# Sparse-attention phase: new spread of the interleaved dense projection over the attention steps, earlier weight loads and splits, and filler matmuls at the start

A Trainium2 kernel in raw Bass, reviewed for correctness before it was run.

## The reference

~~~python
import math
import jax, jax.numpy as jnp
from jax import lax
import numpy as np
D_MODEL = 1024
BATCH = 1
SEQ = 512
DEPTH = 2
CHUNK = 64
N_META = 16
D_FF = 2816
N_BRANCH = 3
BRANCH_W = 512
RW_HEADS = 8
RW_HEAD = 64
RW_LORA_W = 64
RW_LORA_A = 64
RW_LORA_G = 128
RW_COLS = 3 * BRANCH_W + RW_LORA_W + RW_LORA_A + RW_LORA_G
RW_GN_EPS = 64e-5
ML_HEADS = 4
ML_HEAD = 128
ML_CONV = 4
ML_CHUNK = 64
ML_COLS = 4 * BRANCH_W + 2 * ML_HEADS
DSA_HEADS = 8
DSA_HEAD = 64
DSA_LATENT = 128
IDX_HEADS = 8
IDX_HEAD = 64
TOPK_MAX = 256
QBLOCK = 128
DSA_COLS = BRANCH_W + DSA_LATENT + IDX_HEADS * IDX_HEAD + IDX_HEAD + IDX_HEADS
GATE_COLS = N_BRANCH * D_MODEL
N_IN = RW_COLS + ML_COLS + DSA_COLS + GATE_COLS
NORM_EPS = 1e-6
kernel_name = "hybrid_rwkv7_mlstm_dsa_macaron_encoder"
def _split(x, sizes):
    return jnp.split(x, np.cumsum(sizes)[:-1].tolist(), axis=-1)
def _chunk_ids(t_len):
    pos = jnp.arange(t_len)
    return jnp.where(pos < N_META, 0, 1 + (pos - N_META) // CHUNK)
def _rms_norm(x, g):
    xf = x.astype(jnp.float32)
    y = xf * lax.rsqrt(jnp.mean(xf * xf, axis=-1, keepdims=True) + NORM_EPS)
    return (y * g.astype(jnp.float32)).astype(x.dtype)
def _swiglu(x, w_in, w_out):
    gate, up = jnp.split(x @ w_in, 2, axis=-1)
    return (jax.nn.silu(gate) * up) @ w_out
def _causal_dwconv(x, w, b):
    k_w, c = w.shape
    y = lax.conv_general_dilated(x, w[:, None, :].astype(x.dtype), window_strides=(1,),
                                 padding=[(k_w - 1, 0)], dimension_numbers=("NWC", "WIO", "NWC"),
                                 feature_group_count=c)
    return y + b
def _rwkv7_scan(r, w, k, v, kh, a):
    b, _, h, n = r.shape
    def step(s, xs):
        r_t, w_t, k_t, v_t, kh_t, a_t = xs
        sk = jnp.einsum("bhvk,bhk->bhv", s, kh_t)
        s = (s * w_t[:, :, None, :] - sk[..., None] * (a_t * kh_t)[:, :, None, :]
             + v_t[..., None] * k_t[:, :, None, :])
        return s, jnp.einsum("bhvk,bhk->bhv", s, r_t)
    xs = tuple(jnp.moveaxis(t, 1, 0) for t in (r, w, k, v, kh, a))
    _, y = lax.scan(step, jnp.zeros((b, h, n, n), jnp.float32), xs)
    return jnp.moveaxis(y, 0, 1)
def _rwkv7_mixer(p, mu, w0, w_up, a0, a_up, g_up, k_k, k_a, r_k, gn_gain, gn_bias):
    bsz, t_len, _ = p.shape
    f32 = jnp.float32
    prev = jnp.pad(p, ((0, 0), (1, 0), (0, 0)))[:, :-1]
    p = p + (prev - p) * mu
    r, k, v, w_lo, a_lo, g_lo = _split(p, (BRANCH_W, BRANCH_W, BRANCH_W, RW_LORA_W, RW_LORA_A, RW_LORA_G))
    d = (w0 + jnp.tanh(w_lo) @ w_up).astype(f32)
    decay = jnp.exp(-math.exp(-0.5) * jax.nn.sigmoid(d))
    a = jax.nn.sigmoid(a0 + a_lo @ a_up)
    gate = jax.nn.sigmoid(g_lo) @ g_up
    def heads(t):
        return t.astype(f32).reshape(bsz, t_len, RW_HEADS, RW_HEAD)
    kappa = heads(k * k_k)
    kh = kappa / jnp.maximum(jnp.sqrt(jnp.sum(kappa * kappa, axis=-1, keepdims=True)), 1e-12)
    k = k * (1.0 + (a - 1.0) * k_a)
    r_h, k_h, v_h, a_h = heads(r), heads(k), heads(v), heads(a)
    w_h = decay.reshape(bsz, t_len, RW_HEADS, RW_HEAD)
    y = _rwkv7_scan(r_h, w_h, k_h, v_h, kh, a_h)
    mean = jnp.mean(y, axis=-1, keepdims=True)
    var = jnp.mean((y - mean) ** 2, axis=-1, keepdims=True)
    y = (y - mean) * lax.rsqrt(var + RW_GN_EPS)
    y = y * gn_gain.astype(f32).reshape(RW_HEADS, RW_HEAD) + gn_bias.astype(f32).reshape(RW_HEADS, RW_HEAD)
    y = y + jnp.sum(r_h * k_h * r_k.astype(f32), axis=-1, keepdims=True) * v_h
    return (y.reshape(bsz, t_len, BRANCH_W) * gate.astype(f32)).astype(p.dtype)
def _mlstm_mixer(p, conv_w, conv_b, i_bias, f_bias, norm_gain):
    bsz, t_len, _ = p.shape
    f32 = jnp.float32
    qk, v, o, ig, fg = _split(p, (2 * BRANCH_W, BRANCH_W, BRANCH_W, ML_HEADS, ML_HEADS))
    qk = jax.nn.silu(_causal_dwconv(qk, conv_w, conv_b))
    q, k = jnp.split(qk, 2, axis=-1)
    nc = -(-t_len // ML_CHUNK)
    pad = nc * ML_CHUNK - t_len
    def to_chunks(t):
        t = jnp.pad(t.astype(f32), [(0, 0), (0, pad)] + [(0, 0)] * (t.ndim - 2))
        t = t.reshape((bsz, nc, ML_CHUNK) + t.shape[2:])
        return jnp.transpose(t, (1, 0, 3, 2) + tuple(range(4, t.ndim)))
    hd = (bsz, t_len, ML_HEADS, ML_HEAD)
    q_c = to_chunks(q.reshape(hd))
    k_c = to_chunks(k.reshape(hd)) * ML_HEAD ** -0.5
    v_c = to_chunks(v.reshape(hd))
    ig_c = to_chunks(ig + i_bias)
    lf_c = jax.nn.log_sigmoid(to_chunks(fg + f_bias))
    tril = jnp.tril(jnp.ones((ML_CHUNK, ML_CHUNK), bool))
    def step(carry, xs):
        c_st, n_st, m_st = carry
        q_t, k_t, v_t, i_t, lf_t = xs
        b = jnp.cumsum(lf_t, axis=-1)
        g_tot = b[..., -1]
        log_d = jnp.where(tril, b[..., :, None] - b[..., None, :] + i_t[..., None, :], -jnp.inf)
        m_j = jnp.maximum(b + m_st[..., None], jnp.max(log_d, axis=-1))
        s = jnp.einsum("bhjd,bhsd->bhjs", q_t, k_t) * jnp.exp(log_d - m_j[..., None])
        inter = jnp.exp(b + m_st[..., None] - m_j)
        num = jnp.einsum("bhjs,bhsd->bhjd", s, v_t) + inter[..., None] * jnp.einsum("bhvk,bhjk->bhjv", c_st, q_t)
        den = jnp.sum(s, axis=-1) + inter * jnp.einsum("bhk,bhjk->bhj", n_st, q_t)
        h = num / jnp.maximum(jnp.abs(den), jnp.exp(-m_j))[..., None]
        w_log = g_tot[..., None] - b + i_t
        m_new = jnp.maximum(g_tot + m_st, jnp.max(w_log, axis=-1))
        wgt = jnp.exp(w_log - m_new[..., None])
        dec = jnp.exp(g_tot + m_st - m_new)
        c_st = dec[..., None, None] * c_st + jnp.einsum("bhsv,bhsk->bhvk", wgt[..., None] * v_t, k_t)
        n_st = dec[..., None] * n_st + jnp.einsum("bhs,bhsk->bhk", wgt, k_t)
        return (c_st, n_st, m_new), h
    init = (jnp.zeros((bsz, ML_HEADS, ML_HEAD, ML_HEAD), f32),
            jnp.zeros((bsz, ML_HEADS, ML_HEAD), f32),
            jnp.zeros((bsz, ML_HEADS), f32))
    _, h = lax.scan(step, init, (q_c, k_c, v_c, ig_c, lf_c))
    h = jnp.transpose(h, (1, 0, 3, 2, 4)).reshape(bsz, nc * ML_CHUNK, ML_HEADS, ML_HEAD)[:, :t_len]
    h = h * lax.rsqrt(jnp.mean(h * h, axis=-1, keepdims=True) + NORM_EPS)
    h = h.reshape(bsz, t_len, BRANCH_W) * norm_gain.astype(f32)
    return (jax.nn.sigmoid(o.astype(f32)) * h).astype(p.dtype)
def _dsa_mixer(p, kv_norm, w_uk, w_uv, top_k):
    bsz, t_len, _ = p.shape
    f32 = jnp.float32
    q, c_kv, q_idx, k_idx, w_idx = _split(p, (BRANCH_W, DSA_LATENT, IDX_HEADS * IDX_HEAD, IDX_HEAD, IDX_HEADS))
    c_kv = _rms_norm(c_kv, kv_norm)
    q = q.reshape(bsz, t_len, DSA_HEADS, DSA_HEAD)
    q_lat = jnp.einsum("bthd,hdc->bthc", q, w_uk) * DSA_HEAD ** -0.5
    q_idx = q_idx.reshape(bsz, t_len, IDX_HEADS, IDX_HEAD)
    w_idx = w_idx * (IDX_HEADS * IDX_HEAD) ** -0.5
    cid = _chunk_ids(t_len)
    nb = -(-t_len // QBLOCK)
    pad = nb * QBLOCK - t_len
    def blocks(t):
        t = jnp.pad(t, [(0, 0), (0, pad)] + [(0, 0)] * (t.ndim - 2))
        return jnp.moveaxis(t.reshape((bsz, nb, QBLOCK) + t.shape[2:]), 1, 0)
    q_cid = jnp.pad(cid, (0, pad), mode="edge").reshape(nb, QBLOCK)
    def attend(args):
        ql, qi, wi, qc = args
        s = jnp.einsum("bqhd,bkd->bqhk", qi, k_idx)
        score = jnp.einsum("bqhk,bqh->bqk", jax.nn.relu(s), wi).astype(f32)
        allowed = cid[None, :] <= qc[:, None]
        score = jnp.where(allowed[None], score, -jnp.inf)
        top_s, top_i = lax.top_k(score, top_k)
        valid = jnp.isfinite(top_s)
        kv = jax.vmap(lambda c, i: c[i])(c_kv, top_i)
        logits = jnp.einsum("bqhc,bqkc->bqhk", ql, kv).astype(f32)
        logits = jnp.where(valid[:, :, None, :], logits, -jnp.inf)
        prob = jax.nn.softmax(logits, axis=-1).astype(kv.dtype)
        return jnp.einsum("bqhk,bqkc->bqhc", prob, kv)
    o = lax.map(attend, (blocks(q_lat), blocks(q_idx), blocks(w_idx), q_cid))
    o = jnp.moveaxis(o, 0, 1).reshape(bsz, nb * QBLOCK, DSA_HEADS, DSA_LATENT)[:, :t_len]
    y = jnp.einsum("bthc,hcd->bthd", o, w_uv)
    return y.reshape(bsz, t_len, BRANCH_W)
def setup_inputs(seed: int = 0) -> dict:
    key = jax.random.key(seed)
    ks = iter(jax.random.split(key, 32))
    f32 = jnp.float32
    def nrm(shape, scale):
        return jax.random.normal(next(ks), shape, f32) * scale
    return {
        "x": nrm((BATCH, SEQ, D_MODEL), 1.0),
        "meta_tokens": nrm((N_META, D_MODEL), 1.0),
        "norm_gain": 1.0 + nrm((DEPTH, 6, D_MODEL), 0.02),
        "ffn_w_in": nrm((DEPTH, 2, D_MODEL, 2 * D_FF), D_MODEL ** -0.5),
        "ffn_w_out": nrm((DEPTH, 2, D_FF, D_MODEL), D_FF ** -0.5),
        "w_in": nrm((DEPTH, D_MODEL, N_IN), D_MODEL ** -0.5),
        "rw_mu": jax.random.uniform(next(ks), (DEPTH, RW_COLS), f32),
        "rw_w0": jnp.linspace(-6.5, -1.5, BRANCH_W, dtype=f32) + nrm((DEPTH, BRANCH_W), 0.1),
        "rw_w_up": nrm((DEPTH, RW_LORA_W, BRANCH_W), RW_LORA_W ** -0.5),
        "rw_a0": nrm((DEPTH, BRANCH_W), 0.1),
        "rw_a_up": nrm((DEPTH, RW_LORA_A, BRANCH_W), RW_LORA_A ** -0.5),
        "rw_g_up": nrm((DEPTH, RW_LORA_G, BRANCH_W), RW_LORA_G ** -0.5),
        "rw_k_k": 0.85 + nrm((DEPTH, BRANCH_W), 0.02),
        "rw_k_a": 1.0 + nrm((DEPTH, BRANCH_W), 0.02),
        "rw_r_k": nrm((DEPTH, RW_HEADS, RW_HEAD), 0.1),
        "rw_gn_gain": 1.0 + nrm((DEPTH, BRANCH_W), 0.02),
        "rw_gn_bias": nrm((DEPTH, BRANCH_W), 0.02),
        "ml_conv_w": nrm((DEPTH, ML_CONV, 2 * BRANCH_W), ML_CONV ** -0.5),
        "ml_conv_b": nrm((DEPTH, 2 * BRANCH_W), 0.02),
        "ml_i_bias": nrm((DEPTH, ML_HEADS), 0.1),
        "ml_f_bias": jnp.linspace(3.0, 6.0, ML_HEADS, dtype=f32) + nrm((DEPTH, ML_HEADS), 0.1),
        "ml_norm_gain": 1.0 + nrm((DEPTH, BRANCH_W), 0.02),
        "dsa_kv_norm": 1.0 + nrm((DEPTH, DSA_LATENT), 0.02),
        "dsa_w_uk": nrm((DEPTH, DSA_HEADS, DSA_HEAD, DSA_LATENT), DSA_HEAD ** -0.5),
        "dsa_w_uv": nrm((DEPTH, DSA_HEADS, DSA_LATENT, DSA_HEAD), DSA_LATENT ** -0.5),
        "w_branch": nrm((DEPTH, N_BRANCH, BRANCH_W, D_MODEL), BRANCH_W ** -0.5),
        "w_out": nrm((DEPTH, D_MODEL, D_MODEL), D_MODEL ** -0.5),
    }
def reference(x, meta_tokens, norm_gain, ffn_w_in, ffn_w_out, w_in, rw_mu, rw_w0, rw_w_up, rw_a0,
              rw_a_up, rw_g_up, rw_k_k, rw_k_a, rw_r_k, rw_gn_gain, rw_gn_bias, ml_conv_w, ml_conv_b,
              ml_i_bias, ml_f_bias, ml_norm_gain, dsa_kv_norm, dsa_w_uk, dsa_w_uv, w_branch, w_out):
    bsz, seq, d = x.shape
    top_k = min(TOPK_MAX, seq // 4)
    h = jnp.concatenate([jnp.broadcast_to(meta_tokens.astype(x.dtype)[None], (bsz, N_META, d)), x], axis=1)
    t_len = seq + N_META
    for l in range(DEPTH):
        g = norm_gain[l]
        h = h + 0.5 * _rms_norm(_swiglu(_rms_norm(h, g[0]), ffn_w_in[l, 0], ffn_w_out[l, 0]), g[1])
        u = _rms_norm(h, g[2])
        p_rw, p_ml, p_dsa, p_gate = _split(u @ w_in[l], (RW_COLS, ML_COLS, DSA_COLS, GATE_COLS))
        y_rw = _rwkv7_mixer(p_rw, rw_mu[l], rw_w0[l], rw_w_up[l], rw_a0[l], rw_a_up[l], rw_g_up[l],
                            rw_k_k[l], rw_k_a[l], rw_r_k[l], rw_gn_gain[l], rw_gn_bias[l])
        y_ml = _mlstm_mixer(p_ml, ml_conv_w[l], ml_conv_b[l], ml_i_bias[l], ml_f_bias[l], ml_norm_gain[l])
        y_dsa = _dsa_mixer(p_dsa, dsa_kv_norm[l], dsa_w_uk[l], dsa_w_uv[l], top_k)
        branches = jnp.stack([y_rw, y_ml, y_dsa], axis=2)
        proj = jnp.einsum("btgc,gcd->btgd", branches, w_branch[l])
        gates = jax.nn.sigmoid(p_gate.reshape(bsz, t_len, N_BRANCH, d))
        mixed = jnp.sum(gates * proj, axis=2) @ w_out[l]
        h = h + _rms_norm(mixed, g[3])
        h = h + 0.5 * _rms_norm(_swiglu(_rms_norm(h, g[4]), ffn_w_in[l, 1], ffn_w_out[l, 1]), g[5])
    return h[:, N_META:]
_drawn_inputs = setup_inputs
def setup_inputs(seed=0):
    import zlib
    import numpy as np
    out = dict(_drawn_inputs(seed))
    spreads = {}
    factors = {'rw_k_k': 3.073,
     'rw_gn_gain': 2.938,
     'ml_conv_b': 2.812,
     'ml_i_bias': 64.0,
     'ml_norm_gain': 2.836,
     'dsa_kv_norm': 3.766}
    for name, (base, spread) in spreads.items():
        noise = np.random.default_rng([zlib.crc32(name.encode()), seed]).standard_normal(out[name].shape)
        drawn = base * np.exp(spread * noise) if base else spread * noise
        out[name] = __import__('jax').numpy.asarray(drawn.astype(out[name].dtype))
    for name, factor in factors.items():
        out[name] = (out[name] * factor).astype(out[name].dtype)
    return out
~~~

## The kernel before

This version passed the check below.

Parts that the change does not touch are left out, as marked.

~~~python
import math
from contextlib import ExitStack
import numpy as np
import concourse.bass as bass
from concourse import mybir
F32 = mybir.dt.float32
F32R = mybir.dt.float32r
ALU = mybir.AluOpType
ACT = mybir.ActivationFunctionType
AX = mybir.AxisListType.X
ds = bass.ds
P = 128
D_MODEL, SEQ, N_META, DEPTH, D_FF = 1024, 512, 16, 2, 2816
T = SEQ + N_META
H2 = T // 2
KD = D_MODEL // P
KF = D_FF // P
BW = 512
RW_COLS, ML_COLS = 1792, 2056
C_IG = RW_COLS + 2048
C_DSA = RW_COLS + ML_COLS
C_KIDX = C_DSA + BW + P + 512
C_GATE = C_KIDX + 64 + 8
N_IN = C_GATE + 3 * D_MODEL
EPS = 1e-6
GN_EPS = 64e-5
CH = 16
GC = 3
NC = T // CH
NG = T // (CH * GC)
TOPK = 128
FILL, TAKEN, NEG = -3.0e38, -3.3e38, -1.0e30
DECAY = -math.exp(-0.5)
G_NORM, G_CONVW, G_CONVB, G_MU, G_W0, G_A0, G_KK, G_KA, G_RK, G_GG, G_GB, G_MLN, G_KVN = (
    0, 48, 80, 88, 102, 106, 110, 114, 118, 122, 126, 130, 134)
G_END = 135
T_R, T_K, T_V, T_WA, T_G = 0, 4, 8, 12, 13
T_MQ, T_MK, T_MV, T_MO = 14, 18, 22, 26
T_DQ, T_CKV, T_QI = 30, 34, 35
NPROJ = 39
QT = [(0, N_META)] + [(N_META + P * j, P) for j in range(SEQ // P)]
ST_ = [(s, min(P, T - s)) for s in range(0, T, P)]
class Chain:
# ... lines 44 to 49 left out
    def enter(self, i, per):
        self.start, self.per = self.n, per
        self.base = i * per
    def leave(self, count):
        assert self.n - self.start == self.per, (self.n - self.start, self.per)
        self.n = self.start + count * self.per
        self.base = 0
def build_program(nc, x, meta_tokens, norm_gain, ffn_w_in, ffn_w_out, w_in, rw_mu, rw_w0, rw_w_up,
# ... lines 58 to 61 left out
    with ctx:
        sems, names, named, signals = [], {}, {}, []
        def sem(name):
            s = ctx.enter_context(nc.semaphore(name))
# ... lines 66 to 73 left out
        def sb(stack, name, shape, dt=F32, side="left"):
            names[name] = names.get(name, 0) + 1
            return stack.enter_context(nc.sbuf_tensor(f"{name}_{names[name]}", shape, dt, side=side))
        PS = ctx.enter_context(nc.psum_tensor("PS", [P, 8, 512], F32))
# ... lines 78 to 130 left out
        class Params:
            def __init__(self, st):
                self.pa = sb(st, "pa", [P, P])
                self.pb = sb(st, "pb", [P, P])
            def load(self, sp, l):
                pa, pb = self.pa, self.pb
                come = S("params_come")
# ... lines 138 to 229 left out
        class Lead:
# ... lines 231 to 242 left out
            def scalar(self, act, between=None):
                nc.scalar.activation(self.rq[:, 0], ones[:, 0:8], ACT.Sqrt).then_inc(S("table"), 1)
                self.root(act, 0)
                if self.pre is None:
# ... lines 247 to 273 left out
            def spread_out(self, pe, x):
# ... lines 275 to 279 left out
                last.then_inc(S("spread"), 1)
            def occupy(self, pe, count):
                for _ in range(count):
                    nc.tensor.matmul(self.idle, ones[:], ones[:], start=True, stop=True)
            def tensor_post(self, pe):
                self.column_sums(ssq[:, 2], True, False)
                self.column_sums(ssq[:, 1], False, True).then_inc(S("summed"), 1)
                self.occupy(pe, 4)
                self.spread_out(pe, 0)
# ... lines 289 to 385 left out
        def phase_ffn(hh, hl, l, which, pre, gain):
            with ExitStack() as st:
                R = 4
                W, WH, WL = (sb(st, n, [P, R, 4, P], dt) for n, dt in (("W", F32), ("W_high", F32R), ("W_low", F32R)))
# ... lines 390 to 393 left out
                NI = KF // 2
                NIN = 2 * 2 * KF
                PARTS = tuple((k0, min(4, KF - k0)) for k0 in range(0, KF, 4))
                NOUT = len(PARTS) * KD
# ... lines 398 to 401 left out
                with nc.Block() as block:
                    @block.sync
                    def _(sp):
                        def load(n, r, src):
                            sp.wait_ge(S("split"), n + 1)
                            sp.sem_inc(S("asked"), 1)
# ... lines 408 to 552 left out
        def phase_merge(gates, y_of, mh, ml, l, gain, st):
            R = 4
            W, WH, WL = (sb(st, n, [P, R, 4, P], dt) for n, dt in (("W", F32), ("W_high", F32R), ("W_low", F32R)))
# ... lines 556 to 567 left out
            NU = len(units)
# ... lines 569 to 571 left out
            NG = 2 * KD
# ... lines 573 to 713 left out
        def phase_rwkv(pj, pj_dsa, tok, y_of, l, st):
# ... lines 715 to 742 left out
            RAW = 4
            lead = Lead(early, [s4[:, i] for i in range(4)], G_NORM + 2 * KD, (0, 2, 1), False)
            ORDER = (T_WA,) + tuple(range(T_K, T_K + 4)) + (T_G,) + tuple(range(T_R, T_R + 4)) + tuple(
# ... lines 746 to 762 left out
            with nc.Block() as block:
# ... lines 764 to 899 left out
                def _(pe):
# ... lines 901 to 936 left out
                    token_sums(lambda m: s4[:, m], per_parity, 2).then_inc(S("kappa_sums"), 1)
                    dense.blocks(pe, 24)
                    for m in range(4):
                        spread_out(m)
                        dense.blocks(pe, 8)
                    dense.blocks(pe, KD * dense.tiles - dense.given)
                    pe.wait_ge(S("d_out"), dense.tiles)
                    pe.wait_ge(S("kappa_scaled"), 4)
# ... lines 945 to 959 left out
            V, BT, CT = range(3)
            X_P, X_V = range(2)
            PAR = (slice(0, 64), slice(64, P))
# ... lines 963 to 975 left out
            with nc.Block() as block:
# ... lines 977 to 1066 left out
                def _(pe):
                    def both(dst, lhs, rhs, start=True, stop=True):
                        for sl in PAR:
                            last = nc.tensor.matmul(dst(sl), lhs(sl), rhs(sl), start=start, stop=stop,
                                                    skip_group_check=True)
                        return last
                    def step(p, s, c):
# ... lines 1074 to 1164 left out
            with nc.Block() as block:
                y = yb
                pair = lambda q: PS[:, 2 * q:2 * q + 2, 0:H2]
                B_PAIR, S_PAIR, G_PAIR = (1, 2, 1, 2), (3, 1, 3, 1), (0, 2, 0, 2)
# ... lines 1169 to 1224 left out
                def _(pe):
                    def sums(src, weights, q, name):
                        for a in range(2):
                            last = nc.tensor.matmul(pair(q)[:, a], weights, src[:, a * H2:(a + 1) * H2],
                                                    start=True, stop=True)
                        last.then_inc(S(name), 1)
                    def squares(m):
                        pe.wait_ge(S("y_squares"), m + 1)
                        for j, (t0, n) in enumerate(ST_):
                            c = 8 * j + 2 * m
                            last = nc.tensor.matmul(PS[0:n, 0, c:c + 2], s3[:, m, t0:t0 + n], per_parity,
                                                    start=True, stop=True)
                        last.then_inc(S("sum_sq"), 1)
                    def bonus(m):
                        pe.wait_ge(S("bonus_terms"), m + 1)
                        sums(s2[:, m], half_ones[:], B_PAIR[m], "bonus")
                    def spread_out(m):
                        for j, (t0, n) in enumerate(ST_):
                            for b in range(2):
                                c = 8 * j + 2 * m + b
                                last = nc.tensor.matmul(spread(S_PAIR[m])[64 * b:64 * b + 64, t0:t0 + n],
                                                        rq[0:n, c:c + 1].broadcast_to([n, 64]), ident[0:n, 0:n],
                                                        start=True, stop=True)
                        last.then_inc(S("var_spread"), 1)
                    def gates(m):
# ... lines 1250 to 1272 left out
        class Dense:
            UK, RING = 4, 3
            def __init__(self, st, wv, columns, put, banks, pair=False):
                self.W = sb(st, "dW", [P, self.RING, self.UK, P])
                self.WH = sb(st, "dW_high", [P, self.RING, self.UK, P], F32R)
                self.WL = sb(st, "dW_low", [P, self.RING, self.UK, P], F32R)
                self.wv, self.columns, self.put = wv, columns, put
                self.tiles = len(columns)
# ... lines 1281 to 1283 left out
                self.per = KD // self.UK
                self.units = self.tiles * self.per
                self.given, self.split, self.emptied, self.lowered = 0, 0, 0, 0
                self.order = [(t, k0) for t in range(self.tiles) for k0 in range(0, KD, self.UK)]
                if pair:
                    self.order[0:2 * self.per] = [(t, k0) for k0 in range(0, KD, self.UK) for t in range(2)]
                self.arrivals = []
                count = [0] * self.RING
                for u in range(self.units):
                    count[u % self.RING] += 16 * len(columns[self.order[u][0]])
                    self.arrivals.append(count[u % self.RING])
            def load(self, sp, u):
                r, (t, k0) = u % self.RING, self.order[u]
                if u >= self.RING:
                    sp.wait_ge(S("d_split"), u - self.RING + 1)
                for at, c, n in self.columns[t]:
                    sp.dma_start(self.W[:, r, :, at:at + n], self.wv[:, k0:k0 + self.UK, c:c + n]
                                 ).then_inc(landed[r], 16)
            def high(self, act, u):
                r = u % self.RING
                act.wait_ge(landed[r], self.arrivals[u])
                if u >= self.RING:
                    act.wait_ge(S("d_unit"), u - self.RING + 1)
                nc.scalar.activation(self.WH[:, r], self.W[:, r], ACT.Copy).then_inc(S("d_high"), 1)
            def low(self, g, u):
                r = u % self.RING
                g.wait_ge(S("d_high"), u + 1)
                g.tensor_tensor(self.WL[:, r], self.W[:, r], self.WH[:, r].bitcast(F32), ALU.subtract
                                ).then_inc(S("d_split"), 1)
            def lows(self, g, count):
                while self.lowered < min(self.units, count):
                    self.low(g, self.lowered)
                    self.lowered += 1
            def product(self, u, j):
                r, (t, k0) = u % self.RING, self.order[u]
                k = k0 + j
                bank = self.bank[t]
# ... lines 1321 to 1327 left out
            def leading_pair(self, pe, ready):
# ... lines 1329 to 1335 left out
                self.given += 2 * KD
            def blocks(self, pe, n):
                for i in range(self.given, self.given + n):
                    u = i // self.UK
# ... lines 1340 to 1345 left out
                self.given += n
            def after(self, act, given, whole=True):
                while whole and KD * (self.emptied + 1) <= given:
                    t = self.emptied
# ... lines 1350 to 1352 left out
                    self.emptied += 1
                while self.split < min(self.units, given // self.UK + self.RING):
                    self.high(act, self.split)
                    self.split += 1
        def phase_dsa(pj, tok, pj_ml, y_of, l, st):
            H = 8
            Q0, CKV, QI, KI = 0, 4, 5, 9
            qlat = sb(st, "qlat", [P, H, T])
            wuk = sb(st, "wuk", [P, 4, P])
            wuv = sb(st, "wuv", [P, H, 64])
            vh = sb(st, "vh", [P, 5, H * 64])
            wi = sb(st, "wi", [P, 5, H])
            relu = sb(st, "relu", [P, 2, T])
            score = sb(st, "score", [P, T])
            best = sb(st, "best", [P, 8])
            bias = sb(st, "bias", [P, 2, T])
            lg = sb(st, "lg", [P, 3, T])
            pt = sb(st, "pt", [P, 2, 5, P])
            stat = sb(st, "stat", [P, 3, 4])
            sq = lg[:, 2]
            flat = lambda b: PS[:, b:b + 2].rearrange("p a n -> p (a n)")
            ckv = pj[:, CKV]
            NQ = len(QT)
            put = lambda act, t, ps: nc.scalar.activation(halves(pj_ml[:, t]), ps, ACT.Copy)
            dense = Dense(st, w_in[ds(l, 1)].rearrange("a (k p) n -> p (a k) n", p=P),
                          [((0, RW_COLS + P * t, P),) for t in range(16)], put, (6,))
            START = (8, 4, 4)
            TWO, THREE = ((2, 2), (2, 2)), ((1, 2), (1, 2), (1, 1))
            PER_STEP = (TWO + THREE + TWO + TWO + THREE + TWO + TWO) * 2 + ((0, 0),) * H
            share = lambda e: PER_STEP[e]
            given_after = [sum(START) + sum(sum(share(i)) for i in range(e + 1)) for e in range(NQ * H)]
            assert given_after[-1] == 16 * KD
            def spans(nk):
                return ((0, min(nk, 512)),) + (((512, nk),) if nk > 512 else ())
            def meta(j):
                return PS[0:N_META, 6, 0:P] if j == NQ - 1 else PS[0:N_META, 4, 3 * P:4 * P]
            def ahead(j, hd):
                return ("logits", j, hd) if hd < H else ("index", j + 1, hd - H) if j + 2 < NQ else (
                    "logits", j + 1, hd - H) if j + 1 < NQ else None
            with nc.Block() as block:
                @block.sync
                def _(sp):
                    for b in range(2):
                        sp.dma_start(wuk[64 * b:64 * b + 64],
                                     dsa_w_uk[ds(l, 1)].rearrange("o (a b) d c -> b d (o a) c", b=2)[b]
                                     ).then_inc(loaded, 16)
                    sp.dma_start(wuv[:], dsa_w_uv[ds(l, 1)].rearrange("o h c d -> c (o h) d")).then_inc(loaded, 16)
                    for u in range(dense.units):
                        dense.load(sp, u)
                @block.tensor
                def _(pe):
                    def index(j, hd):
                        t0, n = QT[j + 1]
                        s, b, q = j * H + hd, 64 * (hd % 2), hd % 2
                        if hd >= 2:
                            pe.wait_ge(S("relu"), s - 1)
                        elif j:
                            pe.wait_ge(S("logits_out"), (j - 1) * H + 7 + hd)
                        for k0, k1 in spans(t0 + n):
                            last = nc.tensor.matmul(flat(2 * q)[0:n, k0:k1], pj[b:b + 64, QI + hd // 2, t0:t0 + n],
                                                    pj[b:b + 64, KI, k0:k1], start=True, stop=True)
                        last.then_inc(S("index"), 1)
                    def logits(j, hd):
                        t0, n = QT[j]
                        e, q = j * H + hd, hd % 2
                        if hd < 2 and j + 1 < NQ:
                            pe.wait_ge(S("relu"), j * H + 7 + hd)
                        elif e >= 2:
                            pe.wait_ge(S("logits_out"), e - 1)
                        for k0, k1 in spans(t0 + n):
                            last = nc.tensor.matmul(flat(2 * q)[0:n, k0:k1], qlat[:, hd, t0:t0 + n],
                                                    pj[:, CKV, k0:k1], start=True, stop=True)
                        last.then_inc(S("logits"), 1)
                    def turn(j, hd):
                        n = QT[j][1]
                        e = j * H + hd
                        pe.wait_ge(S("probs"), e + 1)
                        if e >= 1:
                            pe.wait_ge(S("probs_turned_out"), e)
                        if hd == 0 and j == NQ - 1:
                            pe.wait_ge(S("d_out"), dense.tiles)
                        for m in range(j + 1):
                            k0, kn = QT[m]
                            dst = meta(j)[:, 0:n] if m == 0 else PS[0:kn, 4, (m - 1) * P:(m - 1) * P + n]
                            last = nc.tensor.transpose(dst, lg[0:n, e % 3, k0:k0 + kn], ident[0:n, 0:n])
                        last.then_inc(S("probs_turned"), 1)
                    def values(j, a):
                        n = QT[j][1]
                        p = j * H // 2 + a
                        pe.wait_ge(S("probs_turned_out"), 2 * p + 2)
                        if p:
                            pe.wait_ge(S("y"), p)
                        for m in range(j + 1):
                            k0, kn = QT[m]
                            for b in range(2):
                                hd = 2 * a + b
                                last = nc.tensor.matmul(PS[64 * b:64 * b + 64, 5, 0:n], vh[0:kn, m, 64 * hd:64 * hd + 64],
                                                        pt[0:kn, b, m, 0:n], start=m == 0, stop=m == j,
                                                        skip_group_check=True)
                        last.then_inc(S("value_made"), 1)
                    pe.wait_ge(S("ckv_squares"), 1)
                    for a in range(2):
                        last = nc.tensor.matmul(PS[:, a, 0:H2], ones[:], sq[:, a * H2:(a + 1) * H2],
                                                start=True, stop=True)
                    last.then_inc(S("ckv_sum"), 1)
                    pe.wait_ge(loaded, 48)
                    for hd in range(H):
                        b, m = 64 * (hd % 2), hd % 2 + 1
                        if hd >= 2:
                            pe.wait_ge(S("qlat"), hd - 1)
                        for a in range(2):
                            last = nc.tensor.matmul(PS[:, 2 * m + a, 0:H2], wuk[b:b + 64, hd // 2],
                                                    pj[b:b + 64, Q0 + hd // 2, a * H2:(a + 1) * H2],
                                                    start=True, stop=True)
                        last.then_inc(S("qlat_made"), 1)
                    dense.blocks(pe, START[0])
                    pe.wait_ge(S("ckv"), 1)
                    pe.wait_ge(S("qlat"), H)
                    for j, (t0, n) in enumerate(QT):
                        nc.tensor.matmul(PS[0:n, j], pj[:, CKV, t0:t0 + n], wuv[:].rearrange("p a d -> p (a d)"),
                                         start=True, stop=True).then_inc(S("vh_made"), 1)
                    pe.wait_ge(S("vh"), 4)
                    index(0, 0)
                    index(0, 1)
                    dense.blocks(pe, START[1])
                    for j, (t0, n) in enumerate(QT):
                        if j + 1 < NQ:
                            index(j, 2)
                            index(j, 3)
                            if j == 0:
                                dense.blocks(pe, START[2])
                            for hd in range(4, H):
                                index(j, hd)
                            logits(j, 0)
                            logits(j, 1)
                        for hd in range(H):
                            before, between = share(j * H + hd)
                            what = ahead(j, hd + 2)
                            if what:
                                (logits if what[0] == "logits" else index)(*what[1:])
                            dense.blocks(pe, before)
                            turn(j, hd)
                            dense.blocks(pe, between)
                            if hd % 2:
                                values(j, hd // 2)
                @block.scalar
                def _(act):
# ... lines 1500 to 1514 left out
                    def probabilities(j, hd):
                        n, nk = QT[j][1], sum(QT[j])
                        e = j * H + hd
                        q = e % 3
                        act.wait_ge(S("recip"), e + 1)
                        nc.scalar.activation(lg[0:n, q, 0:nk], lg[0:n, q, 0:nk], ACT.Copy, scale=stat[0:n, q, 3:4]
                                             ).then_inc(S("probs"), 1)
                    def turned_out(j, hd):
                        n = QT[j][1]
                        e = j * H + hd
                        q = e % 2
                        act.wait_ge(S("probs_turned"), e + 1)
                        if e >= 2:
                            act.wait_ge(S("value_made"), e // 2)
                        if j:
                            nc.scalar.activation(pt[:, q, 1:j + 1, 0:n], PS[:, 4, 0:j * P].rearrange(
                                "p (m n) -> p m n", n=P)[:, :, 0:n], ACT.Copy)
                        nc.scalar.activation(pt[0:N_META, q, 0, 0:n], meta(j)[:, 0:n], ACT.Copy
                                             ).then_inc(S("probs_turned_out"), 1)
                    def values_out(j, a):
                        t0, n = QT[j]
                        act.wait_ge(S("value_made"), j * H // 2 + a + 1)
                        nc.scalar.activation(y_of[2][:, a, t0:t0 + n], PS[:, 5, 0:n], ACT.Copy).then_inc(S("y"), 1)
                    nc.scalar.activation(sq, ckv, ACT.Square).then_inc(S("ckv_squares"), 1)
                    act.wait_ge(S("ckv_recip"), 1)
                    nc.scalar.activation(rs[:], rs[:], ACT.Sqrt).then_inc(S("ckv_rsqrt"), 1)
                    for hd in range(H):
                        act.wait_ge(S("qlat_made"), hd + 1)
                        m = hd % 2 + 1
                        nc.scalar.activation(halves(qlat[:, hd]), PS[:, 2 * m:2 * m + 2, 0:H2], ACT.Copy,
                                             scale=0.125).then_inc(S("qlat"), 1)
                        if hd == 3:
                            dense.after(act, 0)
                    dense.after(act, START[0])
                    for j, (t0, n) in enumerate(QT):
                        if j + 1 < NQ:
                            if j == 0:
                                relus(0, 0)
                                relus(0, 1)
                                dense.after(act, START[0] + START[1])
                            relus(j, 2)
                            relus(j, 3)
                            if j:
                                values_out(j - 1, H // 2 - 1)
                            else:
                                dense.after(act, sum(START))
                            for hd in range(4, H):
                                relus(j, hd)
                        else:
                            values_out(j - 1, H // 2 - 1)
                        exponentials(j, 0)
                        for hd in range(H):
                            if hd + 1 < H:
                                exponentials(j, hd + 1)
                            probabilities(j, hd)
                            if hd and hd % 2 == 0:
                                values_out(j, hd // 2 - 1)
# ... lines 1572 to 1576 left out
                @block.vector
                def _(v):
                    own = Chain(v, dve_own)
                    assert TOPK == 16 * H
                    def scores(j):
                        n, nk = QT[j][1], sum(QT[j])
                        for hd in range(H):
                            s, q = (j - 1) * H + hd, hd % 2
                            v.wait_ge(S("relu"), s + 1)
                            if hd == 0:
                                own(nc.vector.tensor_scalar(score[0:n, 0:nk], relu[0:n, q, 0:nk], wi[0:n, j, hd:hd + 1],
                                                            None, ALU.mult))
                            else:
                                own(nc.vector.scalar_tensor_tensor(
                                    out=score[0:n, 0:nk], in0=relu[0:n, q, 0:nk], scalar=wi[0:n, j, hd:hd + 1],
                                    in1=score[0:n, 0:nk], op0=ALU.mult, op1=ALU.add))
                            v.sem_inc(S("scored"), 1)
                        own(nc.vector.memset(score[0:64, nk - 64:nk], FILL))
                    def select(j):
                        n, nk = QT[j][1], sum(QT[j])
                        own(nc.vector.max(best[0:n], score[0:n, 0:nk]))
                        own(nc.vector.match_replace(score[0:n, 0:nk], best[0:n], score[0:n, 0:nk], TAKEN))
                    v.wait_ge(S("ckv_sum"), 1)
                    own(nc.vector.tensor_scalar(halves(rs[:]), PS[:, 0:2, 0:H2], 1.0 / P, EPS, ALU.mult, ALU.add))
                    nc.vector.reciprocal(rs[:], rs[:]).then_inc(S("ckv_recip"), 1)
                    v.wait_ge(S("ckv_rsqrt"), 1)
                    nc.vector.scalar_tensor_tensor(out=ckv, in0=ckv, scalar=prm[:, G_KVN:G_KVN + 1], in1=rs[:],
                                                   op0=ALU.mult, op1=ALU.mult).then_inc(S("ckv"), 1)
                    dense.lows(v, dense.RING)
                    for j, (t0, n) in enumerate(QT):
                        own(nc.vector.tensor_scalar(wi[0:n, j], tok[0:n, j, 0:H], 512.0 ** -0.5, None, ALU.mult))
                    own(nc.vector.memset(bias[:, 0, 0:N_META], 0.0))
                    for j, (t0, n) in enumerate(QT):
                        v.wait_ge(S("vh_made"), j + 1)
                        nc.vector.tensor_copy(vh[0:n, j], PS[0:n, j]).then_inc(S("vh"), 1)
                    dense.lows(v, dense.RING + START[0] // dense.UK)
                    for j, (t0, n) in enumerate(QT):
                        nk = t0 + n
                        more = j + 1 < NQ
                        if more:
                            scores(j + 1)
                        def maxima(hd):
                            e = j * H + hd
                            q = e % 3
                            v.wait_ge(S("logits"), e + 1)
                            if e >= 3:
                                v.wait_ge(S("probs_turned"), e - 2)
                            own(nc.vector.tensor_tensor_reduce(
                                out=lg[0:n, q, 0:nk], in0=flat(2 * (hd % 2))[0:n, 0:nk], in1=bias[0:n, j % 2, 0:nk],
                                scale=1.0, scalar=TAKEN, op0=ALU.add, op1=ALU.max, accum_out=stat[0:n, q, 0:1]))
# ... lines 1627 to 1631 left out
                        for hd in range(H):
# ... lines 1633 to 1640 left out
                            if more:
                                select(j + 1)
                            dense.lows(v, dense.RING + (given_after[e - 1] if e else sum(START)) // dense.UK)
                        if more:
                            nk1 = sum(QT[j + 1])
# ... lines 1646 to 1649 left out
        def phase_mlstm(pj, tok, gates, y_of, l, st):
            H = 4
            MQ, MK, MV, MO = 0, 4, 8, 12
            NS = len(ST_)
# ... lines 1654 to 1658 left out
            gi, gf = weights[0:4], dd[0:4, 2]
            one4 = ones[0:4, 0:1].broadcast_to([4, T])
            ibf = sb(st, "ibf", [4, 2])
            at = sb(st, "at", [P, NS, 4])
# ... lines 1663 to 1673 left out
            START = (16, 6, 34)
            PER_STEP = (2, 2, 2, 1, 1) + (0,) * (len(steps) - NS)
            given = [sum(START) + sum(PER_STEP[0:e + 1]) for e in range(len(steps))]
            assert given[-1] == KD * dense.tiles
            SHIFT = 512 - P
# ... lines 1679 to 1683 left out
            SPREAD = (4, 0, 4, 0)
            H_SPREAD = (0, 2, 4, 6)
# ... lines 1686 to 1688 left out
            with nc.Block() as block:
                @block.sync
                def _(sp):
                    for c, src in enumerate((ml_i_bias, ml_f_bias)):
                        sp.dma_start(ibf[:, c:c + 1], src[ds(l, 1)].rearrange("a h -> h a")).then_inc(loaded, 16)
                    for u in range(dense.units):
                        dense.load(sp, u)
                @block.tensor
                def _(pe):
                    def scores(e):
# ... lines 1699 to 1704 left out
                        for j0, j1 in spans(s0):
                            last = nc.tensor.matmul(shifted(2 * (e % 2))[0:n, j0:j1], cv[:, MK + hd, s0:s0 + n],
                                                    cv[:, MQ + hd, j0:j1], start=True, stop=True)
                        last.then_inc(S("scores"), 1)
                    def values(e):
# ... lines 1710 to 1716 left out
                        for j0, j1 in spans(s0):
                            last = nc.tensor.matmul(
                                shifted(out_bank(hd))[:, j0:j1], vt[0:n, i, hd * P:(hd + 1) * P], ss[0:n, e % 2, j0:j1],
                                start=i == 0, stop=i == NS - 1 or j1 == P, skip_group_check=True)
                        last.then_inc(S("summed"), 1)
                    def column_sums(dst, src, hd, name):
                        for j, (t0, n) in enumerate(ST_):
                            last = nc.tensor.matmul(dst[0:n, 4 * j + hd:4 * j + hd + 1], src[:, t0:t0 + n],
                                                    ones[:, 0:1], start=True, stop=True, skip_group_check=True)
                        last.then_inc(S(name), 1)
                    def weight_sums(hd):
# ... lines 1728 to 1732 left out
                    def spread_factor(hd):
                        pe.wait_ge(S("factor"), hd + 1)
                        for j, (t0, n) in enumerate(ST_):
                            last = nc.tensor.matmul(flat(H_SPREAD[hd])[:, t0:t0 + n],
                                                    rq[0:n, 4 * j + hd:4 * j + hd + 1].broadcast_to([n, P]),
                                                    ident[0:n, 0:n], start=True, stop=True)
                        last.then_inc(S("h_spread"), 1)
                    for g in range(2):
# ... lines 1741 to 1745 left out
                    for j, (t0, n) in enumerate(ST_):
# ... lines 1747 to 1751 left out
                        last.then_inc(S("v_turned"), 1)
                    dense.blocks(pe, KD)
                    pe.wait_ge(S("gates_in"), 2)
                    dense.blocks(pe, START[0] - KD)
                    pe.wait_ge(S("a"), 1)
                    for j, (t0, n) in enumerate(ST_):
                        last = nc.tensor.transpose(PS[0:n, 0, 4 * j:4 * j + 4], tmp4[:, t0:t0 + n], ident[0:4, 0:4])
                    last.then_inc(S("a_turned"), 1)
                    dense.blocks(pe, START[1])
                    pe.wait_ge(S("m"), 1)
                    for hd in range(H):
# ... lines 1763 to 1768 left out
                        for a in range(2):
                            last = nc.tensor.matmul(pair(SPREAD[hd])[:, a], sel[0:4, hd],
                                                    msum[:, a * H2:(a + 1) * H2], start=True, stop=True)
                        last.then_inc(S("spread"), 1)
                    dense.blocks(pe, START[2])
                    pe.wait_ge(S("floor_exp"), 1)
                    pe.wait_ge(S("spread_out"), H)
# ... lines 1776 to 1780 left out
                    for e, (hd, i) in enumerate(steps):
                        if e == 0:
                            pe.wait_ge(S("d_out"), 6)
                        if e + 1 < len(steps):
                            scores(e + 1)
                        dense.blocks(pe, PER_STEP[e])
                        values(e)
                        if hd and i == 0:
# ... lines 1789 to 1799 left out
                def _(g):
                    lowered = 0
                    while lowered < min(dense.units, dense.RING + sum(START) // dense.UK):
                        dense.low(g, lowered)
                        lowered += 1
                    for e, (hd, i) in enumerate(steps):
# ... lines 1806 to 1808 left out
                        g.affine_select(out=d, in_=d, compare_op=ALU.is_ge, fill=0.0, base=0, pattern=[[1, n]],
                                        channel_multiplier=-1).then_inc(S("decay"), 1)
                        while lowered < min(dense.units, dense.RING + (given[e - 1] if e else sum(START)) // dense.UK):
                            dense.low(g, lowered)
                            lowered += 1
# ... lines 1814 to 1937 left out
                def _(act):
# ... lines 1939 to 1970 left out
                    for m in range(8):
                        dense.after(act, 24 + 4 * m)
                        silu(m)
                    dense.after(act, sum(START))
                    def sums_out(hd):
                        act.wait_ge(S("summed"), NS * (hd + 1))
                        nc.scalar.activation(hy[:, hd], shifted(out_bank(hd)), ACT.Copy).then_inc(S("sums_out"), 1)
                        act.wait_ge(S("sums_out"), hd + 1)
                        nc.scalar.activation(hq[:, hd], hy[:, hd], ACT.Square).then_inc(S("h_squares"), 1)
                    def root(first, last, count):
                        act.wait_ge(S("h_recip"), count)
                        r = rq[:].rearrange("p (j h) -> p j h", h=H)[:, :, first:last]
                        nc.scalar.activation(r, r, ACT.Sqrt).then_inc(S("h_rsqrt"), 1)
# ... lines 1984 to 2043 left out
_INS = ["x", "meta_tokens", "norm_gain", "ffn_w_in", "ffn_w_out", "w_in", "rw_mu", "rw_w0", "rw_w_up", "rw_a0",
        "rw_a_up", "rw_g_up", "rw_k_k", "rw_k_a", "rw_r_k", "rw_gn_gain", "rw_gn_bias", "ml_conv_w", "ml_conv_b",
        "ml_i_bias", "ml_f_bias", "ml_norm_gain", "dsa_kv_norm", "dsa_w_uk", "dsa_w_uv", "w_branch", "w_out"]
def kernel(**inputs):
# ... lines 2048 to 2051 left out
    for name in _INS:
        a = np.ascontiguousarray(inputs[name])
        arrays[f"in_{name}"] = a
        args.append(nc.dram_tensor(f"in_{name}", a.shape, mybir.dt.from_np(a.dtype), kind="ExternalInput").ap())
    args.append(nc.dram_tensor("out_0", (1, SEQ, D_MODEL), F32, kind="ExternalOutput").ap())
# ... lines 2057 to 2060 left out
~~~

## The change

The change keeps TensorE busier in `phase_dsa`. The first three weight units of the interleaved dense projection are loaded before `wuk` and `wuv`. They are split during the `ckv` normalisation, and the first four dense blocks run before the `qlat` products, with a few filler matmuls covering the remaining waits. `PER_STEP` is redistributed so that the early query tiles carry fewer dense blocks per step and the last query tile, which had none, gets one block per head.

~~~diff
--- before.py
+++ after.py
@@ -1377,9 +1377,9 @@
             dense = Dense(st, w_in[ds(l, 1)].rearrange("a (k p) n -> p (a k) n", p=P),
                           [((0, RW_COLS + P * t, P),) for t in range(16)], put, (6,))
             START = (8, 4, 4)
             TWO, THREE = ((2, 2), (2, 2)), ((1, 2), (1, 2), (1, 1))
-            PER_STEP = (TWO + THREE + TWO + TWO + THREE + TWO + TWO) * 2 + ((0, 0),) * H
+            PER_STEP = (THREE + THREE + TWO) * 2 + TWO + THREE + TWO + TWO + THREE + TWO + TWO + ((1, 0),) * H
             share = lambda e: PER_STEP[e]
             given_after = [sum(START) + sum(sum(share(i)) for i in range(e + 1)) for e in range(NQ * H)]
             assert given_after[-1] == 16 * KD
             def spans(nk):
@@ -1391,14 +1391,16 @@
                     "logits", j + 1, hd - H) if j + 1 < NQ else None
             with nc.Block() as block:
                 @block.sync
                 def _(sp):
+                    for u in range(dense.RING):
+                        dense.load(sp, u)
                     for b in range(2):
                         sp.dma_start(wuk[64 * b:64 * b + 64],
                                      dsa_w_uk[ds(l, 1)].rearrange("o (a b) d c -> b d (o a) c", b=2)[b]
                                      ).then_inc(loaded, 16)
                     sp.dma_start(wuv[:], dsa_w_uv[ds(l, 1)].rearrange("o h c d -> c (o h) d")).then_inc(loaded, 16)
-                    for u in range(dense.units):
+                    for u in range(dense.RING, dense.units):
                         dense.load(sp, u)
                 @block.tensor
                 def _(pe):
                     def index(j, hd):
@@ -1449,13 +1451,19 @@
                                 last = nc.tensor.matmul(PS[64 * b:64 * b + 64, 5, 0:n], vh[0:kn, m, 64 * hd:64 * hd + 64],
                                                         pt[0:kn, b, m, 0:n], start=m == 0, stop=m == j,
                                                         skip_group_check=True)
                         last.then_inc(S("value_made"), 1)
+                    def occupy(count):
+                        for _ in range(count):
+                            nc.tensor.matmul(PS[:, 7, 0:P], ones[:], ones[:], start=True, stop=True)
+                    occupy(3)
                     pe.wait_ge(S("ckv_squares"), 1)
                     for a in range(2):
                         last = nc.tensor.matmul(PS[:, a, 0:H2], ones[:], sq[:, a * H2:(a + 1) * H2],
                                                 start=True, stop=True)
                     last.then_inc(S("ckv_sum"), 1)
+                    occupy(6)
+                    dense.blocks(pe, 4)
                     pe.wait_ge(loaded, 48)
                     for hd in range(H):
                         b, m = 64 * (hd % 2), hd % 2 + 1
                         if hd >= 2:
@@ -1464,9 +1472,9 @@
                             last = nc.tensor.matmul(PS[:, 2 * m + a, 0:H2], wuk[b:b + 64, hd // 2],
                                                     pj[b:b + 64, Q0 + hd // 2, a * H2:(a + 1) * H2],
                                                     start=True, stop=True)
                         last.then_inc(S("qlat_made"), 1)
-                    dense.blocks(pe, START[0])
+                    dense.blocks(pe, START[0] - 4)
                     pe.wait_ge(S("ckv"), 1)
                     pe.wait_ge(S("qlat"), H)
                     for j, (t0, n) in enumerate(QT):
                         nc.tensor.matmul(PS[0:n, j], pj[:, CKV, t0:t0 + n], wuv[:].rearrange("p a d -> p (a d)"),
@@ -1535,17 +1543,16 @@
                         t0, n = QT[j]
                         act.wait_ge(S("value_made"), j * H // 2 + a + 1)
                         nc.scalar.activation(y_of[2][:, a, t0:t0 + n], PS[:, 5, 0:n], ACT.Copy).then_inc(S("y"), 1)
                     nc.scalar.activation(sq, ckv, ACT.Square).then_inc(S("ckv_squares"), 1)
+                    dense.after(act, 0)
                     act.wait_ge(S("ckv_recip"), 1)
                     nc.scalar.activation(rs[:], rs[:], ACT.Sqrt).then_inc(S("ckv_rsqrt"), 1)
                     for hd in range(H):
                         act.wait_ge(S("qlat_made"), hd + 1)
                         m = hd % 2 + 1
                         nc.scalar.activation(halves(qlat[:, hd]), PS[:, 2 * m:2 * m + 2, 0:H2], ACT.Copy,
                                              scale=0.125).then_inc(S("qlat"), 1)
-                        if hd == 3:
-                            dense.after(act, 0)
                     dense.after(act, START[0])
                     for j, (t0, n) in enumerate(QT):
                         if j + 1 < NQ:
                             if j == 0:
@@ -1597,9 +1604,11 @@
                         own(nc.vector.max(best[0:n], score[0:n, 0:nk]))
                         own(nc.vector.match_replace(score[0:n, 0:nk], best[0:n], score[0:n, 0:nk], TAKEN))
                     v.wait_ge(S("ckv_sum"), 1)
                     own(nc.vector.tensor_scalar(halves(rs[:]), PS[:, 0:2, 0:H2], 1.0 / P, EPS, ALU.mult, ALU.add))
+                    dense.lows(v, 1)
                     nc.vector.reciprocal(rs[:], rs[:]).then_inc(S("ckv_recip"), 1)
+                    dense.lows(v, 2)
                     v.wait_ge(S("ckv_rsqrt"), 1)
                     nc.vector.scalar_tensor_tensor(out=ckv, in0=ckv, scalar=prm[:, G_KVN:G_KVN + 1], in1=rs[:],
                                                    op0=ALU.mult, op1=ALU.mult).then_inc(S("ckv"), 1)
                     dense.lows(v, dense.RING)
~~~

## The check

The check is the build for the chip, then a run in the instruction-level simulator with its race detector on. The run must end, and the outputs must be finite and agree with the reference within bounds. The ways it can end:

A. it passes
B. a data race: two accesses to the same memory (SBUF, PSUM or DRAM) that nothing orders, a PSUM bank conflict among them
C. a semaphore race: a wait that different increments can meet, or an increment or clear that is not ordered with a wait and can change what the wait sees
D. deadlock or hang: instructions wait on each other for ever, whether the build finds the cycle, the simulator stops, or the run times out
E. NaN or inf turns up in an output or on the way
F. wrong values: finite, but they differ from the reference by more than the check allows
G. a read of memory that was never written or still holds another tile's data, or an access out of bounds
H. the build refuses the kernel: no space, an operand or instruction that the hardware rules do not allow, or a check of the builder such as low-precision accumulation
I. the chip stops the program with an error

## The review, before the run

**Block counts.** `KD` = 8, `UK` = 4, 16 tiles, so there are 128 blocks and 32 units. `THREE` is 3 steps and 8 blocks; `TWO` is 2 steps and 8 blocks. `(THREE + THREE + TWO) * 2` is 16 steps and 48 blocks. The middle run is 16 steps and 56 blocks. `((1, 0),) * H` is 8 steps and 8 blocks. With `sum(START)` = 16 the total is 128 over 40 steps, so the assert on `given_after[-1]` holds.

**Where the last tile finishes.** After step 31, the end of j = 3, `given_after` is 16 + 48 + 56 = 120, which is 15 complete tiles. The eight blocks of tile 15 are spread over steps 32 to 39, all in j = 4 = NQ − 1. In the old table the count after step 31 was already 128.

**The place that deserves the least trust** is `turn`, which the change leaves alone: `if hd == 0 and j == NQ - 1: pe.wait_ge(S("d_out"), dense.tiles)`. Here `dense.tiles` = 16. The wait exists because `meta(NQ - 1)` is `PS[0:N_META, 6, 0:P]`, and bank 6 is the accumulator given to Dense by `(6,)`. It is reached at step 32, after `dense.blocks(pe, before)` with `before` = 1, so TensorE has issued 121 of 128 blocks.

- `d_out` follows emptied tiles: `after` empties tile t only while `KD * (self.emptied + 1) <= given`. The lines with the increment are hidden, but the same wait in `phase_rwkv` follows the issue of every block, which fits one increment per tile.
- At step 32 at most 15 tiles can be out. The sixteenth needs blocks 121 to 127, which come later in the same in-order TensorE program, behind the wait.
- ScalarE cannot help. `turned_out(4, 0)` waits for `probs_turned` ≥ 33, which this same `turn` would signal.
- VectorE then stops for want of later logits or probabilities. Nothing else raises `d_out`, so the run cannot end.

Without the wait, the meta transposes would overwrite bank 6 while tile 15 accumulates there. The wait blocks before that can happen.

**Start of the phase, checked.**
- SP issues units 0 to 2 first; `load` waits only for `u >= self.RING`. The remaining loads keep their order.
- ScalarE runs `dense.after(act, 0)` after `ckv_squares`; it needs only the landed DMAs.
- VectorE needs `ckv_sum`, which TensorE signals before its first dense block. `dense.lows(v, 1)` then gives `d_split` = 1, enough for unit 0 and blocks 0 to 3. No cycle here.
- `reciprocal` still follows an `own(...)` on `rs`. The inserted `low` touches only the W, WH and WL slots.
- `lows` counts with `self.lowered`, so limits 1, 2 and `RING` do not repeat a unit.
- `dense.blocks(pe, START[0] - 4)` brings the count to 8, matching `dense.after(act, START[0])`.

**Banks.** `occupy` writes `PS[:, 7, 0:P]` only before the first dense block, on the same engine, with `start=True`; nobody reads it. The column sums use banks 0 and 1, `qlat` 2 to 5, dense 6 and 7. The first filler trusts the Block boundary to finish the previous phase, as the old unguarded `wuk` load did.

**Steps 0 to 31.** Every tile boundary still falls at the end of a step. VectorE's lookahead of `RING + given_after[e - 1] // UK` covers the units needed, and at step 32 it is capped at 32 units.

**Numerics and shapes.** The products, layouts and dtypes are unchanged, and each dense block is given once.

Chances: A 3%, B 2%, C 1%, D 91%, E 0.5%, F 1%, G 0.5%, H 1%, I 0%.

Forecast: D

## The result

The version deadlocked.

~~~text
DeadlockException: Deadlock detected!
simulate(): machine quiescent with 35 timeline(s) still parked — deadlock:
  core 0 I-10176: parked on DeviceAcquire { device: Engine { engine: PE, component: WAIT_STAGE }, role: OTHER, parts: DeviceParts { mask: 65535, mode: 0 } }
  core 0 I-10176: parked on SemWait { wait: SyncWait { sync_type: semaphore, id: 135, ant_name: Some("signal10"), wait_mode: sem_ge_imm, wait_value: Some(16), wait_reg: None }, receive_overhead_ns: 29 }
  core 0 I-10177: parked on DeviceAcquire { device: Engine { engine: PE, component: WAIT_STAGE }, role: OTHER, parts: DeviceParts { mask: 65535, mode: 0 } }
  core 0 I-10178: parked on DeviceAcquire { device: Engine { engine: PE, component: WAIT_STAGE }, role: OTHER, parts: DeviceParts { mask: 65535, mode: 0 } }
  core 0 I-10179: parked on DeviceAcquire { device: Engine { engine: PE, component: WAIT_STAGE }, role: OTHER, parts: DeviceParts { mask: 65535, mode: 0 } }
  core 0 I-10180: parked on DeviceAcquire { device: Engine { engine: PE, component: WAIT_STAGE }, role: OTHER, parts: DeviceParts { mask: 65535, mode: 0 } }
  core 0 I-10182: parked on DeviceAcquire { device: Engine { engine: PE, component: WAIT_STAGE }, role: OTHER, parts: DeviceParts { mask: 65535, mode: 0 } }
  core 0 I-10183: parked on DeviceAcquire { device: Engine { engine: PE, component: WAIT_STAGE }, role: OTHER, parts: DeviceParts { mask: 65535, mode: 0 } }
  core 0 I-10184: parked on DeviceAcquire { device: Engine { engine: PE, component: WAIT_STAGE }, role: OTHER, parts: DeviceParts { mask: 65535, mode: 0 } }
  core 0 I-10859: parked on SemWait { wait: SyncWait { sync_type: semaphore, id: 140, ant_name: Some("signal15"), wait_mode: sem_ge_imm, wait_value: Some(33), wait_reg: None }, receive_overhead_ns: 4 }
  core 0 I-11774: parked on SemWait { wait: SyncWait { sync_type: semaphore, id: 137, ant_name: Some("signal12"), wait_mode: sem_ge_imm, wait_value: Some(36), wait_reg: None }, receive_overhead_ns: 11 }
  core 0 I-11836: parked on SemWait { wait: SyncWait { sync_type: semaphore, id: 
~~~

## The repair

A later version passed the same check. Against the failing version:

~~~diff
--- before.py
+++ after.py
@@ -1372,19 +1372,19 @@
             sq = lg[:, 2]
             flat = lambda b: PS[:, b:b + 2].rearrange("p a n -> p (a n)")
             ckv = pj[:, CKV]
             NQ = len(QT)
             put = lambda act, t, ps: nc.scalar.activation(halves(pj_ml[:, t]), ps, ACT.Copy)
             dense = Dense(st, w_in[ds(l, 1)].rearrange("a (k p) n -> p (a k) n", p=P),
                           [((0, RW_COLS + P * t, P),) for t in range(16)], put, (6,))
             START = (8, 4, 4)
             TWO, THREE = ((2, 2), (2, 2)), ((1, 2), (1, 2), (1, 1))
-            PER_STEP = (THREE + THREE + TWO) * 2 + TWO + THREE + TWO + TWO + THREE + TWO + TWO + ((1, 0),) * H
+            PER_STEP = (TWO + THREE + TWO + TWO + THREE + TWO + TWO) * 2 + ((0, 0),) * H
             share = lambda e: PER_STEP[e]
             given_after = [sum(START) + sum(sum(share(i)) for i in range(e + 1)) for e in range(NQ * H)]
             assert given_after[-1] == 16 * KD
             def spans(nk):
                 return ((0, min(nk, 512)),) + (((512, nk),) if nk > 512 else ())
             def meta(j):
                 return PS[0:N_META, 6, 0:P] if j == NQ - 1 else PS[0:N_META, 4, 3 * P:4 * P]
             def ahead(j, hd):
                 return ("logits", j, hd) if hd < H else ("index", j + 1, hd - H) if j + 2 < NQ else (
~~~

## Why

**The lines.** Two lines together cause the deadlock. The changed one is the new table, which ends in `TWO + THREE + TWO + TWO + THREE + TWO + TWO + ((1, 0),) * H`. The unchanged one is in `turn`: `if hd == 0 and j == NQ - 1:` followed by `pe.wait_ge(S("d_out"), dense.tiles)`.

**The arithmetic.** There are 16 tiles of `KD` = 8 blocks, so 128 blocks. `sum(START)` is 16, the first sixteen steps give 48 and the next sixteen give 56. After step 31, the end of j = 3, TensorE has given 120 blocks, which is tiles 0 to 14. The last eight blocks, all of tile 15, are set for steps 32 to 39, one each, inside j = 4 = `NQ - 1`.

**Code order on TensorE.** At step 32 the loop runs `dense.blocks(pe, before)`, giving block 120. It then calls `turn(4, 0)`, which holds the waiter: `d_out` ≥ 16. Blocks 121 to 127, the work that must be done before `d_out` can reach 16, are issued at steps 33 to 39, after that wait in the same program.

**Who waits for whom.** TensorE waits for ScalarE to empty tile 15. `after` empties a tile only under `KD * (self.emptied + 1) <= given`, and it needs blocks that TensorE has not issued. TensorE therefore waits on its own later instructions. The transposes behind the wait would have made `probs_turned` reach 33, so `turned_out(4, 0)`, which waits for `e + 1` = 33, stops as well.

**The tool's message.** An instruction on PE is parked on `signal10` with `wait_value: Some(16)`, which is `dense.tiles`. Another instruction, its engine not printed, is parked on `signal15` with 33. That equals the `probs_turned` count for e = 32. `maxima` at e = 35 asks for the same number (`e - 2`), but only after its own wait for 36 `logits`; if that wait is the 36 in the list, the 33 fits `turned_out(4, 0)`. The 36 on `signal12` fits `maxima` at e = 35 waiting for `logits`, since TensorE has issued 35 of them by then.

**Why the wait is there.** At j = 4 the four full key blocks fill all 512 columns of bank 4. The meta block therefore goes to `PS[0:N_META, 6, 0:P]`, inside the dense accumulator. Dropping the wait would let the transposes overwrite tile 15's partial sum.

**The repair.** It restores the old `PER_STEP`. The first 32 steps then give 112 blocks, which with 16 makes 128, and the last eight steps give none. Tile 15 is issued before `turn(4, 0)`, so the wait can be met. This cures the fault: the wait and the bank sharing stay as they were.

**Lines with no part in it.** The earlier loads, `occupy`, `dense.blocks(pe, 4)`, `START[0] - 4`, the moved `dense.after(act, 0)` and the added `dense.lows` calls all remain in the version that passed.

**Not settled.** The signal names are not mapped to `S(...)` names, and the line that raises `d_out` is left out. The repair also undoes the new leading part, `(THREE + THREE + TWO) * 2`, so whether that part works with a table that ends by step 31 is not run.

## On a chip

The same instruction streams would hang a chip too. The Trainium skill's "TensorE: Matmul & The Clock Gate" says matmuls start and complete in program order and only weight loads are pulled ahead, so blocks 121 to 127 could not pass the parked transposes; its "Debugging Trainium Hangs" names unsatisfiable semaphore waits as a usual cause of a hang. No chip run is shown.

## The review in hindsight

The review was right, and the result bears out its mechanism. The deciding step was to count blocks up to a position as well as in total: "After step 31, the end of j = 3, `given_after` is 16 + 48 + 56 = 120, which is 15 complete tiles." It then set that against the untouched wait for `dense.tiles` in `turn`, and found the missing blocks behind the wait in the same TensorE program.

The assert `given_after[-1] == 16 * KD` holds for the new table, so a reader who stopped at the total would have passed it. The review also asked why the wait exists and found bank 6 in `meta`. That explains both why TensorE must stop there and why deleting the wait would be no cure.

It predicted that `turned_out(4, 0)` would stop at 33, and a wait for 33 is in the tool's list. Its closing of the start-up changes is supported by the repaired version, which keeps them and passes. No real flaw shows.

## What to carry to other kernels

When work is redistributed over the steps of a loop, check the running total at every wait that counts that work; an assert on the final total says nothing about when it is done. Search the unchanged code for waits on the completion of the moved work, and compare each with what the same engine has issued before it. A wait for all of it, placed before some of it in one in-order program, can never be met. Before moving such a wait, find what it protects, here a PSUM bank that changes its use in the last trip.
